# A change to a kernel

A Trainium2 kernel in raw Bass. Each change is traced through the code before it is run; then its result is given, and at the end why.

## The inputs

From the reference program:

~~~python
D_MODEL = 1024
BATCH = 1
SEQ = 256
DEPTH = 2
PLE_DIM = 256
NORM_EPS = 1e-6
N_EVEN = (DEPTH + 1) // 2
N_ODD = DEPTH // 2
CHUNK = 64
MIX_WIDTH = D_MODEL
GLA_HEADS = 4
GLA_DV = MIX_WIDTH // (2 * GLA_HEADS)
GLA_DK = GLA_DV // 2
GLA_GATE_RANK = 16
GLA_GATE_NORM = 16.0
RET_HEADS = 4
RET_DV = MIX_WIDTH // (2 * RET_HEADS)
RET_DK = RET_DV // 2
ROPE_BASE = 10000.0
EVEN_SPLIT_SIZES = (GLA_HEADS * GLA_DK, GLA_HEADS * GLA_DK, GLA_HEADS * GLA_DV, GLA_HEADS * GLA_DV, GLA_GATE_RANK, RET_HEADS * RET_DK, RET_HEADS * RET_DK, RET_HEADS * RET_DV, RET_HEADS * RET_DV)
EVEN_PROJ = sum(EVEN_SPLIT_SIZES)
POOL_WINDOWS = (2, 4, 8, 16)
POOL_GROUPS = 4
POOL_WIDTH = MIX_WIDTH // 2
POOL_GROUP_WIDTH = POOL_WIDTH // POOL_GROUPS
S5_H = 16
S5_P = 64
S5_WIDTH = MIX_WIDTH - POOL_WIDTH
S5_GROUPS = S5_WIDTH // S5_H
DT_MIN = 1e-3
DT_MAX = 1e-1
PEER_HEADS = 8
PEER_NKEYS = 128
PEER_EXPERTS = PEER_NKEYS * PEER_NKEYS
PEER_TOPK = 16
PEER_DKEY = 256
PEER_BLOCK = 128
~~~

The reference program's inputs, by name, type and shape:

~~~text
x: float32 [1, 256, 1024]
p: float32 [2, 1, 256, 256]
positions: int32 [256]
norm_mix_w: float32 [2, 1024]
norm_ffn_w: float32 [2, 1024]
norm_ple_w: float32 [2, 1024]
final_norm_w: float32 [1024]
ev_w_in: float32 [1, 1024, 3088]
ev_gla_w_up: float32 [1, 16, 256]
ev_gla_b_up: float32 [1, 256]
ev_gla_norm_w: float32 [1, 128]
ev_ret_norm_w: float32 [1, 512]
ev_w_out: float32 [1, 1024, 1024]
od_w_in: float32 [1, 1024, 1024]
od_pool_w: float32 [1, 4, 128, 128]
od_pool_scale: float32 [1, 512]
od_s5_a_re: float32 [1, 32, 64]
od_s5_a_im: float32 [1, 32, 64]
od_s5_log_dt: float32 [1, 32]
od_s5_b_re: float32 [1, 32, 64, 16]
od_s5_b_im: float32 [1, 32, 64, 16]
od_s5_c_re: float32 [1, 32, 16, 64]
od_s5_c_im: float32 [1, 32, 16, 64]
od_s5_d: float32 [1, 32, 16]
od_s5_w_glu: float32 [1, 512, 512]
od_s5_b_glu: float32 [1, 512]
od_w_out: float32 [1, 1024, 1024]
peer_w_q: float32 [2, 1024, 2048]
peer_sub_keys: float32 [2, 8, 2, 128, 128]
peer_u: float32 [2, 16384, 1024]
peer_v: float32 [2, 16384, 1024]
ple_w_proj: float32 [2, 256, 1024]
ple_w_gate: float32 [2, 1024, 1024]
~~~

## The kernel

This version passes the check below. Parts that the changes do not touch are left out, as marked.

~~~python
from contextlib import ExitStack
import numpy as np
import concourse.bass as bass
from concourse import mybir
ALU = mybir.AluOpType
ACT = mybir.ActivationFunctionType
F32 = mybir.dt.float32
F32R = mybir.dt.float32r
I32 = mybir.dt.int32
U32 = mybir.dt.uint32
AX_X = mybir.AxisListType.X
P = 128
SEQ = 256
NB = SEQ // P
D = 1024
DC = D // P
DEPTH = 2
EPS = 1e-6
CHUNK = 64
HEADS = 8
HD = 64
PAIRS = HEADS // 2
GATE_RANK = 16
GATE_NORM = 16.0
NKEYS = 128
TOPK = 16
PH = 8
HP = 2 * PH
PLE = 256
# ... lines 30 to 35 stand in the diff
C1 = 6.28125
C2 = float(np.float32(TWO_PI - C1))
C3 = float(np.float32(TWO_PI - C1 - C2))
PI_LOW = 3.1415925
LOWEST = -3.4e38
OUTPUTS = []
# ... lines 42 to 71 left out
    for half in range(2):
# ... lines 73 to 81 left out
NUMBER = {name: n for n, (name, _) in enumerate(OUTPUTS)}
RANK = {name: sum(t == taker for _, t in OUTPUTS[:n]) for n, (name, taker) in enumerate(OUTPUTS)}
CONST = {}
def constants():
# ... lines 86 to 89 left out
    scale = HD ** -0.5
# ... lines 91 to 103 left out
        ("time", np.tile(t, (P, 1))),
# ... lines 105 to 110 left out
    return (np.concatenate([a for _, a in parts], axis=1).astype(np.float32),
            np.tile(count.reshape(1, -1), (P, 1)).astype(np.float32))
NCONST = constants()[0].shape[1]
COL = {}
for _name, _w in (("mix0", 8), ("ffn0", 8), ("ple0", 8), ("mix1", 8), ("ffn1", 8), ("ple1", 8), ("bup", 2),
                  ("pscale", 4), ("dskip", 4), ("bglu", 4), ("are", 16), ("aim", 16), ("ldt", 16)):
    _at = sum(w for _, w in COL.values())
    COL[_name] = (_at, _w)
# ... lines 119 to 125 stand in the diff
        def sem(name):
            return ctx.enter_context(nc.semaphore(name))
        banks = [ctx.enter_context(nc.psum_tensor(f"bank{i}", [P, 512], F32)) for i in range(8)]
        big = sb("big", [P, 32768])
        raw = sb("raw", [P, 4096])
        halves = sb("halves", [P, 9216], F32R)
        h = sb("h", [P, NB, D])
        xnT = sb("xnT", [P, DC, SEQ])
# ... lines 134 to 138 left out
        def C(name):
            a, b = CONST[name]
            return cst[:, a:b]
        def K(name, i=0, n=None):
            a, w = COL[name]
            return col[:, a + i:a + (i + n if n else w)]
        def region(base, a, n):
            return base[:, a:a + n]
# ... lines 147 to 149 left out
        s_const = sem("const_loaded")
        s_x = sem("x_loaded")
        s_row = sem("rows_loaded")
        s_up = sem("wup_loaded")
# ... lines 154 to 164 stand in the diff
        pe_out = sem("pe_output")
        taken = {"act": sem("act_took"), "dve": sem("dve_took")}
# ... lines 167 to 201 left out
        s_uh = sem("u_high_ready")
        s_ul = sem("u_low_ready")
        s_uused = sem("u_halves_used")
        s_vh = sem("v_high_ready")
        s_vl = sem("v_low_ready")
        s_vused = sem("v_halves_used")
        s_gelu = sem("gelu_ready")
        s_pm = sem("gated_product")
        s_pf = sem("gated_high_ready")
# ... lines 211 to 217 stand in the diff
        s_xst = sem("s5_states_ready")
        s_xused = sem("s5_states_used")
        s_z = sem("s5_z_ready")
        s_mt = sem("s5_out_ready")
        s_fin = sem("final_ready")
        count = {}
        def done(eng, ins, s):
            count[s] = count.get(s, 0) + 1
            ins.then_inc(s, 1)
            eng.wait_ge(s, count[s])
        def took(eng, ins, who):
            done(eng, ins, taken[who])
        def output(pe, name):
            n = NUMBER[name]
            if n >= 8:
                before, taker = OUTPUTS[n - 8]
                pe.wait_ge(taken[taker], RANK[before] + 1)
            return banks[n % 8]
        def arrive(eng, name):
            eng.wait_ge(pe_out, NUMBER[name] + 1)
            return banks[NUMBER[name] % 8]
        def ready(eng, name):
            eng.wait_ge(taken[dict(OUTPUTS)[name]], RANK[name] + 1)
        wring = [region(big, 4096 * i, 4096).rearrange("p (c n) -> p c n", c=DC) for i in range(3)]
        at = [12288]
        def place(n):
            a = at[0]
# ... lines 245 to 257 stand in the diff
        SGf = place(2048)
# ... lines 259 to 264 left out
        STATE = place(1536).rearrange("p (n q e) -> p n q e", n=3, q=PAIRS)
# ... lines 266 to 269 left out
        trig = [place(64) for _ in range(6)]
        qraw = place(512).rearrange("p (q t) -> p q t", q=2)
# ... lines 272 to 299 stand in the diff
        CAND = region(big, 26624, 2048).rearrange("p (h c) -> p h c", h=PH)
        EQ = region(big, 28672, 2048)
# ... lines 302 to 313 left out
        assert AHEAD % 4 == 0
        LOADS = AHEAD // 4 * 2 + (NKEYS - AHEAD) // 2
# ... lines 316 to 322 stand in the diff
            turns = (stop - start) // n
            with eng.Fori(0, turns) as it:
                for k in range(n):
                    body(it * n + (start + k), it + (start + k) // n, (start + k) % n)
            for b in range(start + turns * n, stop):
                body(b, b // n, b % n)
# ... lines 329 to 333 left out
        def _(sp):
            sp.dma_start(h[:, :, :], x).then_inc(s_x, 16)
            sp.dma_start(cst[:, :], consts).then_inc(s_const, 16)
            sp.dma_start(col[:, :], cols).then_inc(s_const, 16)
            sp.dma_start(posi[:, :], pos).then_inc(s_const, 16)
            sp.dma_start(wra, w_ra).then_inc(s_wra, 16)
            sp.dma_start(wup, w_up).then_inc(s_up, 16)
            for g in range(3):
                sp.dma_start(wring[g], w_even[g]).then_inc(s_win[g], 16)
            sp.dma_start(mix_row, rows[:, 0:D]).then_inc(s_row, 16)
            for g in range(3, 6):
                sp.wait_ge(pe_out, NUMBER[("kaT", "va.1", "ga.1")[g - 3]] + 1)
                sp.dma_start(wring[g % 3], w_even[g]).then_inc(s_win[g % 3], 16)
# ... lines 347 to 369 stand in the diff
                    sp.dma_start(slot[k], table[layer, bass.ds(b, 1)].rearrange("o p n -> p (o n)")).then_inc(s_raw[k], 16)
# ... lines 371 to 374 left out
                def load_both(b, h_, s):
                    load_u(b + 1, 1 - s)
                    load_v(b, s)
# ... lines 378 to 383 left out
                load(u_tab, AHEAD, 0, s_vl, 2 * b0 + 2 * (AHEAD - 3))
                load(u_tab, AHEAD + 1, 1, s_vl, 2 * b0 + 2 * (AHEAD - 2))
# ... lines 386 to 397 stand in the diff
            sp.wait_ge(s_out, 16)
        @block.tensor
        def _(pe):
            def emit(name, ins):
                ins.then_inc(pe_out, 1)
# ... lines 403 to 411 left out
            def product(o, pairs):
                for i, (a, b) in enumerate(pairs):
                    last = pe.matmul(o, a, b, start=(i == 0), stop=(i == len(pairs) - 1))
                return last
# ... lines 416 to 421 left out
            pe.wait_ge(s_const, 48)
# ... lines 423 to 485 left out
            for i in range(4):
# ... lines 487 to 489 left out
                def dst(p, hh):
# ... lines 491 to 517 left out
            tokens_by("mix0", MT, lambda c: wout0[c // 4][:, c % 4, :])
# ... lines 519 to 525 stand in the diff
                        for q in range(2):
# ... lines 527 to 533 stand in the diff
                        for q in range(2):
                            last = pe.matmul(o[:, 256 * q:256 * q + 256], wpool[:, 2 * m + q, :], PM[:, 2 * m + q, :],
                                             start=True, stop=True)
                        emit("pmT", last)
                    pe.wait_ge(s_s5, 32)
                    ready(pe, "udT.1")
                    for half in range(2):
# ... lines 541 to 547 left out
                        pe.wait_ge(s_xst, half + 1)
                        pe.wait_ge(s_c, 1)
# ... lines 550 to 559 left out
                    pe.wait_ge(s_z, 1)
# ... lines 561 to 566 left out
                    ready(pe, "pmT.1")
                    pe.wait_ge(s_mt, 1)
# ... lines 569 to 580 stand in the diff
                for i in range(8):
# ... lines 582 to 588 left out
                def hidden(b, s, bank_free, hi=uh, lo=ul):
                    after(pe, bank_free, b + (b0 - 1))
                    for half in range(2):
                        pe.wait_ge(s_ul, b * 2 + (2 * b0 + half + 1))
# ... lines 593 to 599 left out
                def gated(b, s, first=False, final=False, hi=vh, lo=vl):
                    pe.wait_ge(s_p, b + (b0 + 1))
                    for hf in range(2):
                        pe.wait_ge(s_vl, b * 2 + (2 * b0 + hf + 1))
# ... lines 604 to 643 left out
                both(AHEAD - 1, None, (AHEAD - 1) % 2)
# ... lines 645 to 651 stand in the diff
        def _(act):
            def step(ins):
                done(act, ins, a_step)
# ... lines 655 to 662 left out
            act.activation(trig[2], trig[0], ACT.Sin).then_inc(s_rope_sin, 1)
            act.activation(trig[3], trig[0], ACT.Sin, scale=0.5).then_inc(s_rope_sin, 1)
# ... lines 665 to 675 left out
            act.activation(gl, gd, ACT.Exp).then_inc(s_ge, 1)
            act.activation(gz, gd, ACT.Exp, scale=-1.0).then_inc(s_ge, 1)
            act.activation(ge, ge, ACT.Exp).then_inc(s_ge, 1)
            act.activation(sm(16, 8), gg.rearrange("p (q n i) -> p (q n) i", q=2, i=CHUNK)[:, :, CHUNK - 1],
# ... lines 680 to 685 stand in the diff
                    copy_out(f"{name}.{B}", dst)
# ... lines 687 to 699 left out
            for i in range(4):
                B, c0 = i // 2, 4 * (i % 2)
                o = arrive(act, f"oT.{i}")
                took(act, act.activation(MT[:, c0:c0 + 4, B * P:(B + 1) * P],
# ... lines 704 to 717 stand in the diff
                        copy_out(f"udT.{m}", UD[:, 2 * m:2 * m + 2, :].rearrange("p c t -> p (c t)"))
                    for m in range(2):
                        o = arrive(act, f"pmT.{m}")
# ... lines 721 to 738 stand in the diff
                            else:
                                step(ins)
                norm_rstd(1 + 3 * layer)
                ready(act, f"xnT{1 + 3 * layer}.3")
                if layer:
                    act.wait_ge(s_uused, 2 * NKEYS * layer)
# ... lines 745 to 751 left out
                def high(b, k, turn, parts, signal, used, back):
                    act.wait_ge(s_raw[k], turn * 16 + 16 * (LOADS * layer + 1))
                    for half in range(2):
                        after(act, used, b * 2 + (2 * b0 + half + 1 - 2 * back))
                        act.activation(parts[half], slot[k][:, 512 * half:512 * half + 512], ACT.Copy).then_inc(signal, 1)
# ... lines 757 to 783 left out
                def second_rows(g, k, before):
# ... lines 785 to 791 left out
                    act.activation(rows_, rows_.bitcast(F32), ACT.Relu, scale=-1.0, bias=1.0).then_inc(s_second, 1)
                def gates_out(g, k):
                    act.activation(W[:, AHEAD:NKEYS, bass.ds(g * 4, 4)],
                                   banks[k][:, :].rearrange("p (t b) -> p b t", t=4)[:, AHEAD:NKEYS, :],
                                   ACT.Copy).then_inc(s_wsb, 1)
# ... lines 797 to 808 left out
                act.wait_ge(s_vused, 2 * b0 + 2 * (AHEAD - 1))
# ... lines 810 to 814 left out
                def u_gelu_v(b, h_, s):
                    high_u(b + 1, h_ + s, 1 - s)
                    gelu_v(b, h_, s)
# ... lines 818 to 823 stand in the diff
        @block.gpsimd
        def _(pool):
            for B in range(NB):
                ready(pool, f"sT.{B}")
                for p in range(2):
# ... lines 829 to 834 stand in the diff
                    for half in range(2):
                        pool.wait_ge(s_uh, b * 2 + (2 * NKEYS * layer + half + 1))
                        pool.tensor_tensor(lo[half], slot[k][:, 512 * half:512 * half + 512], hi[half].bitcast(F32),
                                           ALU.subtract).then_inc(s_ul, 1)
                over_b(pool, low_u, 0, AHEAD, 4)
                ready(pool, f"routes{layer}.1")
                def distances(g, k, first):
                    if not first:
                        pool.wait_ge(s_wps, g + (NG * layer - 3))
                    pool.tensor_tensor(OH2[:, k % 4, :, :], C("iota").unsqueeze(1).to_broadcast([P, 4, NKEYS]),
                                       routesT[:, 1, bass.ds(g * 4, 4)].unsqueeze(2).to_broadcast([P, 4, NKEYS]),
                                       ALU.subtract).then_inc(s_far, 1)
                for g in range(4):
                    distances(g, g, True)
# ... lines 849 to 854 stand in the diff
                done(dve, ins, v_step)
            def bcast(ap, shape, axis):
                return ap.unsqueeze(axis).to_broadcast(shape)
# ... lines 858 to 880 left out
            def reduce_angle(ang, k):
                step(dve.tensor_scalar(k, ang, 1.0 / TWO_PI, ROUND, ALU.mult, ALU.add))
                step(dve.tensor_scalar(k, k, -ROUND, None, ALU.add))
                for c in (C1, C2, C3):
                    step(dve.scalar_tensor_tensor(out=ang, in0=k, scalar=-c, in1=ang, op0=ALU.mult, op1=ALU.add))
                return dve.tensor_scalar(ang, ang, PI_LOW, -PI_LOW, ALU.min, ALU.max)
# ... lines 887 to 920 left out
            done(dve, dve.tensor_tensor(QT[:, 0:2, :], qraw, gate3[0], ALU.mult), s_qt)
# ... lines 922 to 927 stand in the diff
                ready(dve, f"qkb.{B}")
# ... lines 929 to 946 left out
            for q in range(2):
                ins = dve.tensor_tensor(QI[:, 2 + q, :].rearrange("p (n i) -> p n i", i=CHUNK),
# ... lines 949 to 959 left out
            for n in range(3):
# ... lines 961 to 963 left out
                else:
                    for q in range(PAIRS):
                        dec = sm(16 + 4 * q + n, 1) if q < 2 else sm(72 + q - 2, 1)
                        ins = dve.scalar_tensor_tensor(out=STATE[:, n, q, :], in0=STATE[:, n - 1, q, :], scalar=dec,
# ... lines 968 to 973 left out
            for B in range(NB):
# ... lines 975 to 977 left out
                ins = dve.tensor_tensor(v, v, bcast(sm(80, 4), [P, 4, P], 2), ALU.subtract)
# ... lines 979 to 991 left out
            step(dve.tensor_tensor(O, O, bcast(mix_row, [P, NB, D], 1), ALU.mult))
            done(dve, dve.tensor_tensor(Of, Of, SGf, ALU.mult), s_oready)
# ... lines 994 to 1067 stand in the diff
                            for ri in range(2):
# ... lines 1069 to 1082 stand in the diff
                            else:
# ... lines 1084 to 1090 stand in the diff
                done(dve, dve.tensor_tensor(xl, xnT[:, :, :], xh.bitcast(F32), ALU.subtract), s_xl)
                idx = tk[0].bitcast(U32).rearrange("p (g k) -> p g k", g=HP)
# ... lines 1093 to 1148 left out
                def onehots(g, k, first):
                    if not first:
                        dve.wait_ge(s_wps, g + (NG * layer - 3))
                    for t in range(4):
                        ins = dve.tensor_scalar(OH1[:, k % 4, t, :], iota, routesT[:, 0, bass.ds(g * 4 + t, 1)],
# ... lines 1154 to 1221 left out
def kernel(x, p, positions, norm_mix_w, norm_ffn_w, norm_ple_w, final_norm_w,
# ... lines 1223 to 1228 left out
    def arr(a):
        return np.asarray(a)
    def tiles(a):
        a = arr(a)
        return a.reshape(-1, P, a.shape[-1]).transpose(1, 0, 2)
# ... lines 1234 to 1239 left out
    consts, counts = constants()
# ... lines 1241 to 1245 left out
    s5_b = np.zeros((4, 2, 16, 4, 2, 2, HD), np.float32)
    s5_c = np.zeros((2, HD, 2, S5_TILES, 2, 16), np.float32)
# ... lines 1248 to 1253 left out
    data = {
        "consts": consts, "counts": counts.reshape(P, 4, SEQ), "cols": cols, "rows": np.tile(rows, (P, 1)),
        "pos": arr(positions).reshape(NB, P).T,
# ... lines 1257 to 1272 stand in the diff
    args = {n[3:]: nc.dram_tensor(n, a.shape, mybir.dt.from_np(a.dtype), kind="ExternalInput").ap()
# ... lines 1274 to 1278 left out
~~~

## The check

Each version is built for the chip and then run in the instruction-level simulator with its race detector on. The run must end, and the outputs must be finite and agree with the reference within bounds. A version can fail by a data race, a semaphore race, a deadlock, NaN or inf, wrong values, a read of memory that it has not written, or a refusal by the build. The simulator fills memory that was never written with NaN and refuses most reads of bytes that still belong to an earlier tile.

## Change 1, to the kernel above

~~~diff
--- before.py
+++ after.py
@@ -30,6 +30,8 @@
 S5_TILES = 16
 AHEAD = 40
 NG = SEQ // 4
+PLE_FROM = 48
+ODD_FROM = 98
 WINDOWS = (2, 4, 8, 16)
 TWO_PI = 2.0 * np.pi
 ROUND = 1.5 * 2.0 ** 23
@@ -119,7 +121,7 @@
 NCOL = sum(w for _, w in COL.values())
 SITES = ("mix0", "ffn0", "ple0", "mix1", "ffn1", "ple1")
 def program(nc, consts, counts, cols, rows, pos, x, pT, w_even, w_ra, w_up, w_out0, w_odd, w_pool, s5_b, s5_c,
-            w_glu, w_out1, w_q, keys, u_tab, v_tab, w_ple, w_gate, out):
+            w_glu, w_out1, w_q, keys, u_tab, v_tab, w_ple, out):
     with ExitStack() as ctx:
         def sb(name, shape, dt=F32):
             return ctx.enter_context(nc.sbuf_tensor(name, shape, dt))
@@ -154,11 +156,12 @@
         s_win = [sem(f"w_even_loaded{i}") for i in range(3)]
         s_wra = sem("w_ra_loaded")
         s_wout = sem("w_out_loaded")
-        s_wq = sem("w_q_loaded")
+        s_wq = [sem(f"w_q_loaded{i}") for i in range(4)]
         s_keys = sem("keys_loaded")
         s_ple = sem("ple_loaded")
         s_odd = sem("w_odd_loaded")
         s_s5 = sem("s5_loaded")
+        s_counts = sem("window_counts_loaded")
         s_late = sem("glu_pool_loaded")
         s_raw = [sem(f"table_slot_loaded{i}") for i in range(4)]
         s_out = sem("out_stored")
@@ -211,7 +214,9 @@
         s_p = sem("gated_ready")
         s_par_a = sem("s5_par_act")
         s_par_v = sem("s5_par_dve")
-        s_ang = sem("s5_angle_ready")
+        s_coef = sem("s5_coefficients_ready")
+        p_step = sem("pool_step")
+        s_ang = sem("s5_angles_ready")
         s_sin = sem("s5_sin_ready")
         s_c = sem("s5_c_ready")
         s_pool = sem("pooled_ready")
@@ -245,13 +250,13 @@
             at[0] += n
             assert at[0] <= 32768, at[0]
             return region(big, a, n)
-        mix_row = place(1024)
-        wup = place(256)[0:GATE_RANK, :]
-        wra = place(128).rearrange("p (c n) -> p c n", c=DC)
         QT = place(1024).rearrange("p (q t) -> p q t", q=PAIRS)
         KT = place(1024).rearrange("p (q t) -> p q t", q=PAIRS)
         QI = place(1024).rearrange("p (q t) -> p q t", q=PAIRS)
         KI = place(1024).rearrange("p (b f) -> p b f", b=NB)
+        mix_row = place(1024)
+        wup = place(256)[0:GATE_RANK, :]
+        wra = place(128).rearrange("p (c n) -> p c n", c=DC)
         Vf = place(2048)
         V = Vf.rearrange("p (b f) -> p b f", b=NB)
         MT = Vf.rearrange("p (c t) -> p c t", c=DC)
@@ -272,28 +277,28 @@
         kraw = place(512).rearrange("p (q t) -> p q t", q=2)
         wout0 = [w.rearrange("p c n -> p (c n)").rearrange("p (c n) -> p c n", c=4) for w in wring[0:2]]
         wout1 = [raw[:, :].rearrange("p (c n) -> p c n", c=4), region(big, 8192, 4096).rearrange("p (c n) -> p c n", c=4)]
-        wodd = region(big, 0, 8192).rearrange("p (c n) -> p c n", c=DC)
-        wglu = region(big, 0, 2048).rearrange("p (c n) -> p c n", c=4)
-        wpool = region(big, 2048, 512).rearrange("p (g n) -> p g n", g=4)
-        SGL = region(big, 2560, 1024).rearrange("p (c t) -> p c t", c=4)
-        PM = region(big, 3584, 1024).rearrange("p (c t) -> p c t", c=4)
-        P1 = region(big, 4608, 1024).rearrange("p (c t) -> p c t", c=4)
-        P2 = region(big, 5632, 1024).rearrange("p (c t) -> p c t", c=4)
-        INV = region(big, 6656, 1024).rearrange("p (c t) -> p c t", c=4)
-        cosE = region(big, 8192, 2048).rearrange("p (j t) -> p j t", j=8)
-        sinE = region(big, 10240, 2048).rearrange("p (j t) -> p j t", j=8)
-        VS = region(big, 12288, 4096)
-        YS = region(big, 16384, 4096)
-        WS = region(big, 20480, 4096)
-        s5b = region(big, 24576, 1024).rearrange("p (q r n) -> p q r n", q=4, r=2)
-        s5c = region(big, 25600, 1024).rearrange("p (r j n) -> p r j n", r=2, j=S5_TILES)
-        s5d = region(big, 26624, 1024).rearrange("p (r j n) -> p r j n", r=2, j=S5_TILES)
-        UC = region(big, 27648, 1024).rearrange("p (c t) -> p c t", c=4)
-        UD = region(big, 28672, 1024).rearrange("p (c t) -> p c t", c=4)
-        MT1 = region(big, 29696, 2048).rearrange("p (c t) -> p c t", c=DC)
-        Z = region(big, 31744, 1024).rearrange("p (c t) -> p c t", c=4)
-        YD = SGL
-        wq = region(big, 0, 16384).rearrange("p (c n) -> p c n", c=DC)
+        cosE = region(big, 0, 4096).rearrange("p (j t) -> p j t", j=S5_TILES)
+        VS = region(big, 4096, 4096)
+        YS = region(big, 8192, 4096)
+        ANG = region(big, 12800, 4096)
+        sinE = ANG.rearrange("p (j t) -> p j t", j=S5_TILES)
+        wodd = region(big, 16896, 8192).rearrange("p (c n) -> p c n", c=DC)
+        WS = region(big, 16896, 4096)
+        wglu = region(big, 20992, 2048).rearrange("p (c n) -> p c n", c=4)
+        wpool = region(big, 23040, 512).rearrange("p (g n) -> p g n", g=4)
+        PM = region(big, 23552, 1024).rearrange("p (c t) -> p c t", c=4)
+        s5b = region(big, 25088, 1024).rearrange("p (q r n) -> p q r n", q=4, r=2)
+        s5c = region(big, 26112, 1024).rearrange("p (r j n) -> p r j n", r=2, j=S5_TILES)
+        s5d = region(big, 27136, 1024).rearrange("p (r j n) -> p r j n", r=2, j=S5_TILES)
+        s5t = region(big, 28160, 512).rearrange("p (j n) -> p j n", n=32)
+        MT1 = region(big, 28672, 2048).rearrange("p (c t) -> p c t", c=DC)
+        INV = MT1[:, 4:8, :]
+        UC = region(big, 30720, 1024).rearrange("p (c t) -> p c t", c=4)
+        UD = region(big, 31744, 1024).rearrange("p (c t) -> p c t", c=4)
+        P1, P2 = xnT[:, 0:4, :], xnT[:, 4:8, :]
+        Z, SGL = P1, P2
+        wq = [[region(big, a, 4096).rearrange("p (c n) -> p c n", c=DC) for a in places]
+              for places in ((8192, 12288, 0, 4096), (0, 12288, 4096, 20480))]
         qT = region(big, 16384, 4096).rearrange("p (g t) -> p g t", g=HP)
         SC = region(big, 20480, 4096).rearrange("p (b g k) -> p b g k", b=NB, g=HP)
         keysT = region(big, 24576, 2048).rearrange("p (g k) -> p g k", g=HP)
@@ -316,7 +321,7 @@
         wgate = region(big, 0, 8192).rearrange("p (c n) -> p c n", c=DC)
         wple = region(big, 8192, 2048).rearrange("p (c n) -> p c n", c=2)
         pTs = region(big, 10240, 512).rearrange("p (c t) -> p c t", c=2)
-        GT = region(big, 12288, 2048).rearrange("p (b f) -> p b f", b=NB)
+        GT = region(big, 10752, 2048).rearrange("p (b f) -> p b f", b=NB)
         def sm(i, n):
             return small[:, i:i + n]
         def over_b(eng, body, start, stop, n=2):
@@ -347,23 +352,36 @@
             for i in range(2):
                 sp.wait_ge(pe_out, NUMBER[("qkb.1", "vb.1")[i]] + 1)
                 sp.dma_start(wout0[i], w_out0[:, 4 * i:4 * i + 4, :]).then_inc(s_wout, 16)
+            def load_wq(layer, g):
+                sp.dma_start(wq[layer][g], w_q[layer, g]).then_inc(s_wq[g], 16)
+            sp.wait_ge(pe_out, NUMBER["gb.1"] + 1)
+            load_wq(0, 0)
+            sp.wait_ge(pe_out, NUMBER["o.3"] + 1)
+            load_wq(0, 1)
             for layer in range(DEPTH):
                 if layer:
-                    sp.wait_ge(taken["dve"], RANK["ple0.3"] + 1)
-                    sp.dma_start(wodd, w_odd).then_inc(s_odd, 16)
-                    sp.dma_start(s5b, s5_b).then_inc(s_s5, 16)
-                    sp.dma_start(s5c, s5_c).then_inc(s_s5, 16)
+                    sp.wait_ge(s_ul, 2 * NKEYS)
+                    sp.wait_ge(s_vl, 2 * NKEYS)
                     sp.dma_start(wout1[0], w_out1[:, 0:4, :]).then_inc(s_wout, 16)
+                    sp.wait_ge(pe_out, NUMBER["xnT3.3"] + 1)
+                    sp.dma_start(INV, counts).then_inc(s_counts, 16)
                     sp.wait_ge(pe_out, NUMBER["udT.1"] + 1)
+                    sp.dma_start(wpool, w_pool).then_inc(s_late, 16)
                     sp.dma_start(wglu, w_glu).then_inc(s_late, 16)
-                    sp.dma_start(wpool, w_pool).then_inc(s_late, 16)
-                    sp.dma_start(INV, counts).then_inc(s_late, 16)
                     sp.wait_ge(s_xst, 2)
                     sp.dma_start(wout1[1], w_out1[:, 4:8, :]).then_inc(s_wout, 16)
+                    load_wq(1, 0)
+                    load_wq(1, 1)
+                    sp.wait_ge(pe_out, NUMBER["ys.1"] + 1)
+                    load_wq(1, 2)
+                    sp.wait_ge(pe_out, NUMBER["glu.1"] + 1)
+                    load_wq(1, 3)
+                else:
+                    sp.wait_ge(pe_out, NUMBER["mix0.3"] + 1)
+                    load_wq(0, 2)
+                    load_wq(0, 3)
+                sp.dma_start(keysT, keys[layer]).then_inc(s_keys, 16)
                 sp.wait_ge(pe_out, NUMBER[f"mix{layer}.3"] + 1)
-                for q in range(2):
-                    sp.dma_start(wq[:, 4 * q:4 * q + 4, :], w_q[layer, :, 4 * q:4 * q + 4, :]).then_inc(s_wq, 16)
-                sp.dma_start(keysT, keys[layer]).then_inc(s_keys, 16)
                 b0 = NKEYS * layer
                 def load(table, b, k, written, count):
                     after(sp, written, count)
@@ -386,12 +404,31 @@
                 load(v_tab, AHEAD, 2, s_vl, 2 * b0 + 2 * (AHEAD - 1))
                 load_u(AHEAD + 2, 0)
                 load(v_tab, AHEAD + 1, 3, s_vl, 2 * b0 + 2 * AHEAD)
-                over_b(sp, load_both, AHEAD + 2, NKEYS - 1)
+                def load_and_ple(b, q, k):
+                    load_both(b, None, k % 2)
+                    if k == 0:
+                        sp.dma_start(big[:, bass.ds((q - PLE_FROM // 4) * D, D)],
+                                     w_ple[layer, bass.ds(q - PLE_FROM // 4, 1)].rearrange("o p n -> p (o n)")
+                                     ).then_inc(s_ple, 16)
+                def load_and_odd(b, h_, s):
+                    load_both(b, h_, s)
+                    if s == 0:
+                        sp.dma_start(big[:, bass.ds((h_ - ODD_FROM // 2) * D + 16896, D)],
+                                     w_odd[bass.ds(h_ - ODD_FROM // 2, 1)].rearrange("o p n -> p (o n)")
+                                     ).then_inc(s_odd, 16)
+                over_b(sp, load_both, AHEAD + 2, PLE_FROM)
+                over_b(sp, load_and_ple, PLE_FROM, PLE_FROM + 40, 4)
+                sp.dma_start(pTs, pT[layer]).then_inc(s_ple, 16)
+                if layer == 0:
+                    over_b(sp, load_both, PLE_FROM + 40, ODD_FROM)
+                    over_b(sp, load_and_odd, ODD_FROM, ODD_FROM + 16)
+                    sp.dma_start(s5c, s5_c).then_inc(s_s5, 16)
+                    load_both(ODD_FROM + 16, None, 0)
+                    sp.dma_start(s5b, s5_b).then_inc(s_s5, 16)
+                    over_b(sp, load_both, ODD_FROM + 17, NKEYS - 1)
+                else:
+                    over_b(sp, load_both, PLE_FROM + 40, NKEYS - 1)
                 load_v(NKEYS - 1, 1)
-                sp.wait_ge(s_p, NKEYS * (layer + 1))
-                sp.dma_start(wgate, w_gate[layer]).then_inc(s_ple, 16)
-                sp.dma_start(wple, w_ple[layer]).then_inc(s_ple, 16)
-                sp.dma_start(pTs, pT[layer]).then_inc(s_ple, 16)
             sp.dma_start(final_row, rows[:, D:2 * D]).then_inc(s_row, 16)
             sp.wait_ge(s_fin, 2)
             sp.dma_start(out, xs).then_inc(s_out, 16)
@@ -519,7 +556,7 @@
             for layer in range(DEPTH):
                 if layer:
                     transpose_norm(3)
-                    pe.wait_ge(s_odd, 16)
+                    pe.wait_ge(s_odd, 16 * DC)
                     for m in range(4):
                         name = ("ucT.0", "ucT.1", "udT.0", "udT.1")[m]
                         o = output(pe, name)
@@ -527,7 +564,7 @@
                             f = 256 * m + P * q
                             last = product(o[:, 256 * q:256 * q + 256], [(wodd[:, c, f:f + P], xnT[:, c, :]) for c in range(DC)])
                         emit(name, last)
-                    pe.wait_ge(s_late, 48)
+                    pe.wait_ge(s_late, 32)
                     pe.wait_ge(s_pool, 1)
                     for m in range(2):
                         o = output(pe, f"pmT.{m}")
@@ -569,12 +606,13 @@
                     pe.wait_ge(s_wout, 64)
                     tokens_by("mix1", MT1, lambda c: wout1[c // 4][:, c % 4, :])
                 transpose_norm(1 + 3 * layer)
-                pe.wait_ge(s_wq, 32 * (layer + 1))
                 for m in range(8):
+                    if m % 2 == 0:
+                        pe.wait_ge(s_wq[m // 2], 16 * (layer + 1))
                     o = output(pe, f"q{layer}.{m}")
                     for q in range(2):
-                        f = 256 * m + P * q
-                        last = product(o[:, 256 * q:256 * q + 256], [(wq[:, c, f:f + P], xnT[:, c, :]) for c in range(DC)])
+                        f = 256 * (m % 2) + P * q
+                        last = product(o[:, 256 * q:256 * q + 256], [(wq[layer][m // 2][:, c, f:f + P], xnT[:, c, :]) for c in range(DC)])
                     emit("q", last)
                 pe.wait_ge(s_keys, 16 * (layer + 1))
                 ready(pe, f"q{layer}.7")
@@ -645,7 +683,7 @@
                 over_b(pe, both, AHEAD, NKEYS - 1)
                 gated(NKEYS - 1, 1, final=True)
                 transpose_norm(2 + 3 * layer)
-                pe.wait_ge(s_ple, 48 * (layer + 1))
+                pe.wait_ge(s_ple, 16 * 11 * (layer + 1))
                 tokens_by(f"gate{layer}", xnT, lambda c: wgate[:, c, :])
                 tokens_by(f"ple{layer}", pTs, lambda c: wple[:, c, :], n=2)
         @block.scalar
@@ -680,6 +718,13 @@
                            ACT.Exp).then_inc(s_ge, 1)
             act.wait_ge(s_ge, 4)
             act.activation(gg, gg, ACT.Exp).then_inc(s_ge, 1)
+            act.wait_ge(s_const, 48)
+            done(act, act.activation(sm(100, 16), K("ldt"), ACT.Exp), s_par_a)
+            act.wait_ge(s_par_v, 2)
+            done(act, act.activation(sm(148, 16), sm(116, 16), ACT.Exp), s_par_a)
+            act.wait_ge(s_par_v, 3)
+            done(act, act.activation(sm(164, 16), sm(132, 16), ACT.Sin), s_par_a)
+            done(act, act.activation(sm(180, 16), sm(132, 16), ACT.Sin, scale=0.5), s_par_a)
             for name in ("qkb", "vb", "gb"):
                 for B in range(NB):
                     dst = {"qkb": QKB[:, B, :], "vb": V[:, B, 512:1024], "gb": SG[:, B, 512:1024]}[name]
@@ -704,14 +749,11 @@
                                          o[:, :].rearrange("p (c t) -> p c t", c=4), ACT.Copy), "act")
             for layer in range(DEPTH):
                 if layer:
-                    act.wait_ge(s_const, 48)
-                    done(act, act.activation(sm(100, 16), K("ldt"), ACT.Exp), s_par_a)
-                    act.wait_ge(s_par_v, 2)
-                    done(act, act.activation(sm(148, 16), sm(116, 16), ACT.Exp), s_par_a)
-                    act.wait_ge(s_par_v, 3)
-                    done(act, act.activation(sm(164, 16), sm(132, 16), ACT.Sin), s_par_a)
-                    done(act, act.activation(sm(180, 16), sm(132, 16), ACT.Sin, scale=0.5), s_par_a)
                     norm_rstd(3)
+                    step(act.activation(cosE.rearrange("p j t -> p (j t)"), ANG, ACT.Sin, scale=0.5))
+                    done(act, act.activation(ANG, ANG, ACT.Sin), s_sin)
+                    step(act.activation(cosE, cosE, ACT.Square))
+                    done(act, act.activation(cosE, cosE, ACT.Copy, scale=-2.0, bias=1.0), s_sin)
                     for m in range(2):
                         copy_out(f"ucT.{m}", UC[:, 2 * m:2 * m + 2, :].rearrange("p c t -> p (c t)"))
                     for m in range(2):
@@ -721,18 +763,12 @@
                         step(act.activation(MT1[:, 2 * m, :], o[:, 0:256], ACT.Copy, scale=K("pscale", 2 * m, 1)))
                         took(act, act.activation(MT1[:, 2 * m + 1, :], o[:, 256:512], ACT.Copy,
                                                  scale=K("pscale", 2 * m + 1, 1)), "act")
-                    for half in range(2):
-                        act.wait_ge(s_ang, half + 1)
-                        ang = YS[:, 0:2048]
-                        act.activation(sinE.rearrange("p j t -> p (j t)"), ang, ACT.Sin).then_inc(s_sin, 1)
-                        act.activation(cosE.rearrange("p j t -> p (j t)"), ang, ACT.Sin, scale=0.5).then_inc(s_sin, 1)
                     ready(act, "ys.1")
-                    done(act, act.activation(Z.rearrange("p c t -> p (c t)"), YD.rearrange("p c t -> p (c t)"),
-                                             ACT.Gelu), s_z)
+                    done(act, act.activation(Z, Z, ACT.Gelu), s_z)
                     for m in range(2):
                         o = arrive(act, f"glu.{m}")
                         for q in range(2):
-                            ins = act.activation(P1[:, 2 * m + q, :], o[:, 256 * q:256 * q + 256], ACT.Sigmoid,
+                            ins = act.activation(SGL[:, 2 * m + q, :], o[:, 256 * q:256 * q + 256], ACT.Sigmoid,
                                                  bias=K("bglu", 2 * m + q, 1))
                             if q:
                                 took(act, ins, "act")
@@ -818,6 +854,8 @@
                 over_b(act, u_gelu_v, AHEAD, NKEYS - 1)
                 gelu_v(NKEYS - 1, NKEYS // 2 - 1, 1)
                 norm_rstd(2 + 3 * layer)
+                if layer == 0:
+                    act.wait_ge(s_ang, 4)
                 for i in range(4):
                     copy_out(f"gate{layer}.{i}", GT[:, i // 2, 512 * (i % 2):512 * (i % 2) + 512], func=ACT.Sigmoid)
             norm_rstd(6)
@@ -829,6 +867,46 @@
                     v = ST[CHUNK * p:CHUNK * p + CHUNK, B, 0:4, :]
                     done(pool, pool.affine_select(out=v, in_=v, compare_op=ALU.is_ge, fill=0.0, base=0,
                                                   pattern=[[0, 4], [1, CHUNK]], channel_multiplier=-1), s_masked_p)
+            def step(ins):
+                done(pool, ins, p_step)
+            def s5_angles():
+                pool.wait_ge(s_p, 66)
+                pool.wait_ge(s_coef, 1)
+                k, kc = region(big, 10752, 1024), region(big, 11776, 1024)
+                for i in range(4):
+                    a = ANG[:, 1024 * i:1024 * i + 1024]
+                    step(pool.tensor_tensor(a.rearrange("p (j t) -> p j t", j=4),
+                                            C("time").unsqueeze(1).to_broadcast([P, 4, SEQ]),
+                                            sm(132 + 4 * i, 4).unsqueeze(2).to_broadcast([P, 4, SEQ]), ALU.mult))
+                    step(pool.tensor_scalar(k, a, 1.0 / TWO_PI, ROUND, ALU.mult, ALU.add))
+                    step(pool.tensor_scalar(k, k, -ROUND, None, ALU.add))
+                    for c in (C1, C2, C3):
+                        step(pool.tensor_scalar(kc, k, -c, None, ALU.mult))
+                        step(pool.tensor_tensor(a, a, kc, ALU.add))
+                    done(pool, pool.tensor_scalar(a, a, PI_LOW, -PI_LOW, ALU.min, ALU.max), s_ang)
+            def s5_output_map():
+                pool.wait_ge(s_p, 112)
+                pool.wait_ge(s_s5, 32)
+                cre, cim, ncre, ncim = [sm(i, 16).unsqueeze(2).to_broadcast([P, S5_TILES, 32])
+                                        for i in (276, 292, 460, 476)]
+                step(pool.tensor_tensor(s5t, s5c[:, 1, :, :], cim, ALU.mult))
+                step(pool.tensor_tensor(s5d[:, 0, :, :], s5c[:, 0, :, :], cre, ALU.mult))
+                step(pool.tensor_tensor(s5d[:, 0, :, :], s5d[:, 0, :, :], s5t, ALU.subtract))
+                step(pool.tensor_tensor(s5t, s5c[:, 0, :, :], ncim, ALU.mult))
+                step(pool.tensor_tensor(s5d[:, 1, :, :], s5c[:, 1, :, :], ncre, ALU.mult))
+                done(pool, pool.tensor_tensor(s5d[:, 1, :, :], s5d[:, 1, :, :], s5t, ALU.add), s_c)
+            def pooling():
+                ready(pool, "udT.1")
+                pool.wait_ge(s_counts, 16)
+                src, dst = UC, P1
+                for k, w in enumerate((1, 2, 4, 8)):
+                    step(pool.tensor_copy(dst[:, k:4, 0:w], src[:, k:4, 0:w]))
+                    step(pool.tensor_tensor(dst[:, k:4, w:SEQ], src[:, k:4, w:SEQ], src[:, k:4, 0:SEQ - w], ALU.add))
+                    src, dst = dst, (P2 if dst is P1 else P1)
+                for g in range(4):
+                    s_ = P1 if g % 2 == 0 else P2
+                    step(pool.tensor_tensor(PM[:, g, :], s_[:, g, :], INV[:, g, :], ALU.mult))
+                done(pool, pool.tensor_tensor(PM, PM, UC, ALU.subtract), s_pool)
             for layer in range(DEPTH):
                 def low_u(b, q, k):
                     hi, lo = halves_of[k % 2]
@@ -849,6 +927,10 @@
                 with pool.Fori(1, NG // 4) as it:
                     for k in range(4):
                         distances(it * 4 + k, k, False)
+                if layer == 0:
+                    s5_angles()
+                    s5_output_map()
+                    pooling()
         @block.vector
         def _(dve):
             def step(ins):
@@ -922,6 +1004,30 @@
             done(dve, dve.tensor_tensor(KT[:, 0:2, :], kraw, gate3[1], ALU.mult), s_qt)
             done(dve, dve.tensor_tensor(QI[:, 0:2, :], qraw, gate3[2], ALU.mult), s_qt)
             done(dve, dve.tensor_tensor(kraw, kraw, gate3[3], ALU.mult), s_qt)
+            dve.wait_ge(s_par_a, 1)
+            done(dve, dve.tensor_tensor(sm(116, 16), K("are"), sm(100, 16), ALU.mult), s_par_v)
+            done(dve, dve.tensor_tensor(sm(132, 16), K("aim"), sm(100, 16), ALU.mult), s_par_v)
+            done(dve, reduce_angle(sm(132, 16), sm(196, 16)), s_par_v)
+            dve.wait_ge(s_par_a, 4)
+            step(dve.tensor_tensor(sm(180, 16), sm(180, 16), sm(180, 16), ALU.mult))
+            step(dve.tensor_scalar(sm(180, 16), sm(180, 16), -2.0, 1.0, ALU.mult, ALU.add))
+            step(dve.tensor_tensor(sm(212, 16), sm(148, 16), sm(180, 16), ALU.mult))
+            step(dve.tensor_scalar(sm(212, 16), sm(212, 16), -1.0, None, ALU.add))
+            step(dve.tensor_tensor(sm(228, 16), sm(148, 16), sm(164, 16), ALU.mult))
+            step(dve.tensor_tensor(sm(244, 16), K("are"), K("are"), ALU.mult))
+            step(dve.tensor_tensor(sm(260, 16), K("aim"), K("aim"), ALU.mult))
+            step(dve.tensor_tensor(sm(244, 16), sm(244, 16), sm(260, 16), ALU.add))
+            step(dve.reciprocal(sm(244, 16), sm(244, 16)))
+            step(dve.tensor_tensor(sm(276, 16), sm(212, 16), K("are"), ALU.mult))
+            step(dve.tensor_tensor(sm(260, 16), sm(228, 16), K("aim"), ALU.mult))
+            step(dve.tensor_tensor(sm(276, 16), sm(276, 16), sm(260, 16), ALU.add))
+            step(dve.tensor_tensor(sm(276, 16), sm(276, 16), sm(244, 16), ALU.mult))
+            step(dve.tensor_tensor(sm(292, 16), sm(228, 16), K("are"), ALU.mult))
+            step(dve.tensor_tensor(sm(260, 16), sm(212, 16), K("aim"), ALU.mult))
+            step(dve.tensor_tensor(sm(292, 16), sm(292, 16), sm(260, 16), ALU.subtract))
+            step(dve.tensor_tensor(sm(292, 16), sm(292, 16), sm(244, 16), ALU.mult))
+            step(dve.tensor_scalar(sm(460, 16), sm(276, 16), -1.0, None, ALU.mult))
+            done(dve, dve.tensor_scalar(sm(476, 16), sm(292, 16), -1.0, None, ALU.mult), s_coef)
             sinr, cosr = trig[2], trig[3]
             tmp = SQf = STATE.rearrange("p n q e -> p (n q e)")
             for B in range(NB):
@@ -994,74 +1100,20 @@
             add_to_h("mix0")
             for layer in range(DEPTH):
                 if layer:
-                    dve.wait_ge(s_par_a, 1)
-                    done(dve, dve.tensor_tensor(sm(116, 16), K("are"), sm(100, 16), ALU.mult), s_par_v)
-                    done(dve, dve.tensor_tensor(sm(132, 16), K("aim"), sm(100, 16), ALU.mult), s_par_v)
-                    done(dve, reduce_angle(sm(132, 16), sm(196, 16)), s_par_v)
-                    dve.wait_ge(s_par_a, 4)
-                    step(dve.tensor_tensor(sm(180, 16), sm(180, 16), sm(180, 16), ALU.mult))
-                    step(dve.tensor_scalar(sm(180, 16), sm(180, 16), -2.0, 1.0, ALU.mult, ALU.add))
-                    step(dve.tensor_tensor(sm(212, 16), sm(148, 16), sm(180, 16), ALU.mult))
-                    step(dve.tensor_scalar(sm(212, 16), sm(212, 16), -1.0, None, ALU.add))
-                    step(dve.tensor_tensor(sm(228, 16), sm(148, 16), sm(164, 16), ALU.mult))
-                    step(dve.tensor_tensor(sm(244, 16), K("are"), K("are"), ALU.mult))
-                    step(dve.tensor_tensor(sm(260, 16), K("aim"), K("aim"), ALU.mult))
-                    step(dve.tensor_tensor(sm(244, 16), sm(244, 16), sm(260, 16), ALU.add))
-                    step(dve.reciprocal(sm(244, 16), sm(244, 16)))
-                    step(dve.tensor_tensor(sm(276, 16), sm(212, 16), K("are"), ALU.mult))
-                    step(dve.tensor_tensor(sm(260, 16), sm(228, 16), K("aim"), ALU.mult))
-                    step(dve.tensor_tensor(sm(276, 16), sm(276, 16), sm(260, 16), ALU.add))
-                    step(dve.tensor_tensor(sm(276, 16), sm(276, 16), sm(244, 16), ALU.mult))
-                    step(dve.tensor_tensor(sm(292, 16), sm(228, 16), K("are"), ALU.mult))
-                    step(dve.tensor_tensor(sm(260, 16), sm(212, 16), K("aim"), ALU.mult))
-                    step(dve.tensor_tensor(sm(292, 16), sm(292, 16), sm(260, 16), ALU.subtract))
-                    step(dve.tensor_tensor(sm(292, 16), sm(292, 16), sm(244, 16), ALU.mult))
                     norm(3)
-                    dve.wait_ge(s_s5, 32)
-                    cre = bcast(sm(276, 16), [P, S5_TILES, 32], 2)
-                    cim = bcast(sm(292, 16), [P, S5_TILES, 32], 2)
-                    ta = WS[:, 0:512].rearrange("p (j n) -> p j n", n=32)
-                    step(dve.tensor_tensor(ta, s5c[:, 1, :, :], cim, ALU.mult))
-                    step(dve.tensor_tensor(s5d[:, 0, :, :], s5c[:, 0, :, :], cre, ALU.mult))
-                    step(dve.tensor_tensor(s5d[:, 0, :, :], s5d[:, 0, :, :], ta, ALU.subtract))
-                    step(dve.tensor_tensor(ta, s5c[:, 0, :, :], cim, ALU.mult))
-                    step(dve.tensor_tensor(s5d[:, 1, :, :], s5c[:, 1, :, :], cre, ALU.mult))
-                    step(dve.tensor_tensor(s5d[:, 1, :, :], s5d[:, 1, :, :], ta, ALU.add))
-                    done(dve, dve.tensor_scalar(s5d[:, 1, :, :], s5d[:, 1, :, :], -1.0, None, ALU.mult), s_c)
-                    def angles(half):
-                        a3 = YS[:, 0:2048].rearrange("p (j t) -> p j t", j=8)
-                        step(dve.tensor_tensor(a3, bcast(C("time"), [P, 8, SEQ], 1),
-                                               bcast(sm(132 + 8 * half, 8), [P, 8, SEQ], 2), ALU.mult))
-                        done(dve, reduce_angle(YS[:, 0:2048], YS[:, 2048:4096]), s_ang)
-                    angles(0)
-                    ready(dve, "ucT.1")
-                    dve.wait_ge(s_late, 48)
-                    src, dst = UC, P1
-                    for k, w in enumerate((1, 2, 4, 8)):
-                        step(dve.tensor_copy(dst[:, k:4, 0:w], src[:, k:4, 0:w]))
-                        step(dve.tensor_tensor(dst[:, k:4, w:SEQ], src[:, k:4, w:SEQ], src[:, k:4, 0:SEQ - w], ALU.add))
-                        src, dst = dst, (P2 if dst is P1 else P1)
-                    for g in range(4):
-                        s_ = P1 if g % 2 == 0 else P2
-                        step(dve.tensor_tensor(PM[:, g, :], s_[:, g, :], INV[:, g, :], ALU.mult))
-                    done(dve, dve.tensor_tensor(PM, PM, UC, ALU.subtract), s_pool)
                     v4 = VS.rearrange("p (r j t) -> p r j t", r=2, j=8)
                     y4 = YS.rearrange("p (r j t) -> p r j t", r=2, j=8)
                     w4 = WS.rearrange("p (r j t) -> p r j t", r=2, j=8)
                     for half in range(2):
-                        if half:
-                            angles(1)
-                        dve.wait_ge(s_sin, 2 * half + 2)
-                        c2 = cosE.rearrange("p j t -> p (j t)")
-                        step(dve.tensor_tensor(c2, c2, c2, ALU.mult))
-                        step(dve.tensor_scalar(c2, c2, -2.0, 1.0, ALU.mult, ALU.add))
+                        if half == 0:
+                            dve.wait_ge(s_sin, 2)
                         m1 = WS[:, 0:512].rearrange("p (r t) -> p r t", r=2)
                         m2 = WS[:, 512:1024].rearrange("p (r t) -> p r t", r=2)
                         for j in range(8):
                             o = arrive(dve, f"bu.{8 * half + j}")
                             b3 = o[:, :].rearrange("p (r t) -> p r t", r=2)
-                            step(dve.tensor_tensor(m1, b3, bcast(cosE[:, j, :], [P, 2, SEQ], 1), ALU.mult))
-                            took(dve, dve.tensor_tensor(m2, b3, bcast(sinE[:, j, :], [P, 2, SEQ], 1), ALU.mult), "dve")
+                            step(dve.tensor_tensor(m1, b3, bcast(cosE[:, 8 * half + j, :], [P, 2, SEQ], 1), ALU.mult))
+                            took(dve, dve.tensor_tensor(m2, b3, bcast(sinE[:, 8 * half + j, :], [P, 2, SEQ], 1), ALU.mult), "dve")
                             step(dve.tensor_tensor(v4[:, 0, j, :], m1[:, 0, :], m2[:, 1, :], ALU.add))
                             step(dve.tensor_tensor(v4[:, 1, j, :], m1[:, 1, :], m2[:, 0, :], ALU.subtract))
                             mag = sm(148 + 8 * half + j, 1).to_broadcast([P, SEQ])
@@ -1069,14 +1121,16 @@
                                 ins = dve.tensor_tensor_scan(y4[:, ri, j, :], mag, v4[:, ri, j, :], 0.0, ALU.mult, ALU.add)
                                 step(ins)
                         for ri in range(2):
-                            step(dve.tensor_tensor(v4[:, ri, :, :], y4[:, ri, :, :], cosE, ALU.mult))
-                            step(dve.tensor_tensor(w4[:, ri, :, :], y4[:, ri, :, :], sinE, ALU.mult))
+                            step(dve.tensor_tensor(v4[:, ri, :, :], y4[:, ri, :, :], cosE[:, 8 * half:8 * half + 8, :], ALU.mult))
+                            step(dve.tensor_tensor(w4[:, ri, :, :], y4[:, ri, :, :], sinE[:, 8 * half:8 * half + 8, :], ALU.mult))
                         step(dve.tensor_tensor(v4[:, 0, :, :], v4[:, 0, :, :], w4[:, 1, :, :], ALU.subtract))
                         done(dve, dve.tensor_tensor(v4[:, 1, :, :], v4[:, 1, :, :], w4[:, 0, :, :], ALU.add), s_xst)
+                        if half == 0:
+                            dve.wait_ge(s_pool, 1)
                         o = arrive(dve, f"ys.{half}")
                         for q in range(2):
                             f = 2 * half + q
-                            ins = dve.scalar_tensor_tensor(out=YD[:, f, :], in0=UD[:, f, :], scalar=K("dskip", f, 1),
+                            ins = dve.scalar_tensor_tensor(out=Z[:, f, :], in0=UD[:, f, :], scalar=K("dskip", f, 1),
                                                            in1=o[:, 256 * q:256 * q + 256], op0=ALU.mult, op1=ALU.add)
                             if q:
                                 took(dve, ins, "dve")
@@ -1084,7 +1138,7 @@
                                 step(ins)
                     dve.wait_ge(s_z, 1)
                     ready(dve, "glu.1")
-                    done(dve, dve.tensor_tensor(MT1[:, 4:8, :], Z, P1, ALU.mult), s_mt)
+                    done(dve, dve.tensor_tensor(MT1[:, 4:8, :], Z, SGL, ALU.mult), s_mt)
                     add_to_h("mix1")
                 norm(1 + 3 * layer)
                 dve.wait_ge(s_xh, layer + 1)
@@ -1257,16 +1311,15 @@
         "x": arr(x)[0].reshape(NB, P, D).transpose(1, 0, 2),
         "pT": arr(p)[:, 0].transpose(0, 2, 1).reshape(DEPTH, 2, P, SEQ).transpose(0, 2, 1, 3),
         "w_even": np.stack([tiles(g) for g in groups]), "w_ra": tiles(r_a), "w_up": arr(ev_gla_w_up)[0],
-        "w_out0": tiles(arr(ev_w_out)[0]), "w_odd": tiles(arr(od_w_in)[0]),
+        "w_out0": tiles(arr(ev_w_out)[0]), "w_odd": arr(od_w_in)[0].reshape(DC, P, D),
         "w_pool": arr(od_pool_w)[0].transpose(1, 0, 2),
         "s5_b": s5_b.reshape(P, 4, 2, P), "s5_c": s5_c.reshape(P, 2, S5_TILES, 32),
         "w_glu": tiles(arr(od_s5_w_glu)[0]), "w_out1": tiles(arr(od_w_out)[0]),
-        "w_q": np.stack([tiles(w) for w in arr(peer_w_q)]),
+        "w_q": np.stack([np.stack([tiles(g) for g in np.split(w, 4, axis=1)]) for w in arr(peer_w_q)]),
         "keys": arr(peer_sub_keys).reshape(DEPTH, HP, NKEYS, P).transpose(0, 3, 1, 2),
         "u_tab": arr(peer_u).reshape(DEPTH, NKEYS, NKEYS, DC, P).transpose(0, 2, 4, 3, 1).reshape(DEPTH, NKEYS, P, D),
         "v_tab": arr(peer_v).reshape(DEPTH, NKEYS, NKEYS, D).transpose(0, 2, 1, 3),
-        "w_ple": np.stack([tiles(w) for w in arr(ple_w_proj)]),
-        "w_gate": np.stack([tiles(w) for w in arr(ple_w_gate)]),
+        "w_ple": np.concatenate([arr(ple_w_gate).reshape(DEPTH, DC, P, D), arr(ple_w_proj).reshape(DEPTH, 2, P, D)], 1),
     }
     data = {f"in_{n}": np.ascontiguousarray(a) for n, a in data.items()}
     nc = bacc.Bacc("TRN2", target_bir_lowering=False, num_devices=1)
~~~

### Trace

1. The diff, in order.
- Constants `PLE_FROM = 48`, `ODD_FROM = 98`; `w_gate` leaves the argument list.
- Semaphores: `s_wq` becomes four; `s_counts`, `s_coef`, `p_step` are new.
- Layout of `big`: QT/KT/QI/KI move to 12288..16384 and `mix_row`, `wup`, `wra` behind them. The S5 buffers are re-placed, P1/P2/Z/SGL become `xnT`, `wq` becomes eight views, GT moves to 10752.
- SP: early `load_wq`, gate/ple rows, `w_odd` and s5 loads inside the table loop; the waits on `s_p` and on `ple0.3` go.
- PE: new counts for `s_odd`, `s_late`, `s_wq`, `s_ple`.
- ACT: S5 parameter exps and sines move early; sine and cosine are taken for 16 tiles at once.
- Pool: `s5_angles`, `s5_output_map`, `pooling`.
- DVE: coefficients move early; angles, map and pooling go.
- Host: `w_odd`, `w_q`, `w_ple` are reshaped.

2. Early parameters. Could ACT and DVE block each other? ACT does `sm(100)` (`s_par_a` 1) and waits `s_par_v` 2. DVE waits `s_par_a` 1, then gives `s_par_v` 1, 2, 3. ACT gives 2, 3, 4 and DVE waits 4. ACT needs DVE only for instructions that depend on `s_par_a` 1, and DVE's `qkb` wait comes after the block. No cycle is printed. `K("are")` is covered by ACT's `s_const` 48 through `s_par_a`. Within columns 100..308, `sm(148, 16)` must now last from mixer 0 to layer 1, and `sm(132, 16)`, `sm(276, 16)` and `sm(292, 16)` until Pool has read them; 460..492 are new. The width of `small` and some of its other users are left out.

3. `load_wq` for layer 0. Group 0 goes to 8192 (`wring[2]`) after `gb.1`. That ring slot held `w_even[5]`, loaded after `ga.1`, so `gb` is its reader by the order of names. Group 1 goes to 12288..16384, exactly QT, KT, QI, KI (four times 1024), after `o.3`. Does DVE still need something there? The later line `bcast(mix_row, ...)` reads `mix_row`, now at 16384, outside. The emission of the `o` outputs is left out; by the Trainium skill's TensorE page matmuls complete in program order, so `o.3` covers earlier PE reads. Groups 2 and 3 replace `wout0` after `mix0.3`. PE waits `s_wq[m // 2]` at 16, and at 32 in layer 1; one DMA each. Closed.

4. Loads inside the loop. `W[:, AHEAD:NKEYS, ...]` has shape [NKEYS, SEQ], 128 × 256 = 32768. Its definition is left out, but the size equals `big`, so W[b] plausibly covers columns 256b..256b+256.
- `load_and_ple`: n = 4, start 48. First trip q = 12, columns 0..1024, b 0..3, while SP is at b = 48. Middle trip q = 17, b 20..23, at 68. Last trip q = 21, columns 9216..10240, b 36..39, at 84. The visible pattern of `load` calls waits for the v split about two blocks back, and the v halves wait for PE's use, so the consumer lags SP by a few blocks; 45 or more separate them.
- `pTs` is b 40, 41, at SP 88.
- `load_and_odd`: h_ = 49..56, SP b 98..112; row i covers b 66+4i..69+4i, last 94..97 at SP 112.
- `s5c` at 26112 is b 102..105, after SP 113. `s5b` at 25088 is b 98..101, after 114. The margins are 8 or more.

5. Does every block load once? 42..47, 48..87, 88..97, 98..113, 114, then `over_b(115, 127)`: 6 turns, k = 0 gives b = 115, s = 115 % 2 = 1; k = 1 gives 116, s = 0; the last is 126. Layer 1: 88..126, 19 turns and the leftover 126 with s = 0. `load_v(127, 1)` ends both. Closed.

6. Counts. `s_ple`: 10 rows + pTs = 11 × 16 = 176 a layer, matching `16 * 11 * (layer + 1)`. `s_odd`: 8 × 16 = 128. `s_s5`: 32. `s_late`: wpool and wglu, 32. Each wait is for the full total of the DMAs sharing its semaphore.

7. Pool in layer 0. `s_p` 66 releases b 0..65, 66 × 256 = 16896, the end of ANG; k and kc at 10752..12800 lie below. `s_p` 112 gives 28672, the end of `s5t`. GT (10752..12800) overlaps k and kc; ACT waits `s_ang` 4, and four `done` calls supply it. Each Pool instruction of the angles and the map waits on its own completion, through `step` or `done`. No operand is in PSUM. The map: s5d[0] = c0·cre − c1·cim; s5d[1] = c0·(−cim) + c1·(−cre), the old negated sum. Equal.

8. ACT tables. cosE (0..4096) overwrites `wgate` after `norm_rstd(3)`, which needs the ple0 result and so the gate0 matmuls. ANG was awaited at `s_ang` 4. sin(a/2) is taken before the in-place sin(a); square and −2x+1 follow. `s_sin` reaches 2, DVE's wait. All 16 tiles exist, so `cosE[:, 8 * half + j, :]` stays in range.

9. Pooling and xnT. P1 is written after `ready(pool, "udT.1")`, so the wodd matmuls that read xnT are complete. INV loads after `xnT3.3`, and Pool waits `s_counts` 16. PM at 23552 lies in dead `wodd`. DVE writes Z (= P1) only after `s_pool` 1; SGL (= P2) follows `s_z`. INV shares MT1[4:8], which DVE writes after `s_pool`. Closed.

10. WS at 16896 overlaps `wodd`. DVE first writes m1 after `arrive(dve, "bu.0")`, behind udT.1 on PE. wglu and wpool load after udT.1. WS ends at 20992, where wglu begins. Closed.

11. Layer 1 weights. After `s_xst` 2, DVE has finished cosE, sinE, YS and WS, so 0, 12288 and 8192 are free. 4096 (VS) is loaded after `ys.1`, 20480 (WS tail, wglu, wpool, PM) after `glu.1`, with pmT earlier on PE. keysT at 24576..26624 replaces s5b and part of s5c: bu matmuls and the Pool map are over. `wout1[0]` in `raw` waits for `s_ul` and `s_vl` at 256, all layer-0 reads of the slots; table loads of layer 1 still wait `mix1.3`. Deadlock? PE's pmT needs Pool, Pool needs INV and udT.1, SP gives INV after `xnT3.3`. No cycle.

12. The removed `s_p` wait also stood before the `final_row` load. SP now reaches it after `load_v(127, 1)`, with up to a few blocks of W unread. If `final_row` lay in the last columns of `big` this would be a race; its definition is left out, so this stays open. The same holds for norm scratch against ANG and `wodd`, though INV's wait on `xnT3.3` suggests its place was considered.

13. Host. Rows of `w_odd` and `w_ple` of shape [P, D] match wodd[:, c] and wgate[:, c]; the two proj rows land at 8192, `wple`. `np.split(w, 4, axis=1)` gives 512 columns a group, 8 × 512 = 4096, indexed `256 * (m % 2) + P * q`. The dynamic SBUF destination of a DMA is new in form; its bounds (last end 10240, and 25088) hold.

14. No printed line yields a fault. The riskiest new accesses are the in-loop writes into W's space, closed by the block lag of step 4 and by `s_p` 66 and 112. What remains are unseen places: `final_row`, norm scratch and the columns of `small`. The forecast is a pass.

Verdict before the run: it passes the check (chance of passing: 75 in 100).

### Result

The version passed the check.

## Why change 1 passed

A near version failed with a data race:

~~~text
RaceCondition: Single-core race (core 0)
WRITE(raw) without proper synchronization with prior op READ(raw) which is Activation instruction #889, but this WRITE is only synchronized with Activation instructions through #888. The current op is SDMA packets on HWDGE queue of SP (qSPDynamicHW) engines 0,1,2,3,4,5,6,7,8,9,10,11,12,13,14,15 (#297 on engine 0).
Prior Instruction I-3703 : ACT Activation wait:S[u_halves_used]>=253 out=[dt.float32r@halves_set+4096:[[9216, 128], [1, 512]]] in=[dt.float32@raw_set+1024:[[4096, 128], [1, 512]], 0, 1, 0] func=ActivationFunctionType.Copy  update:S[u_high_ready]++1
[cut]
~~~

From that version to this one:

~~~diff
--- before.py
+++ after.py
@@ -361,4 +361,6 @@
             for layer in range(DEPTH):
                 if layer:
+                    sp.wait_ge(s_ul, 2 * NKEYS)
+                    sp.wait_ge(s_vl, 2 * NKEYS)
                     sp.dma_start(wout1[0], w_out1[:, 0:4, :]).then_inc(s_wout, 16)
                     sp.wait_ge(pe_out, NUMBER["xnT3.3"] + 1)
@@ -749,5 +751,4 @@
                 if layer:
                     norm_rstd(3)
-                    act.wait_ge(s_ang, 4)
                     step(act.activation(cosE.rearrange("p j t -> p (j t)"), ANG, ACT.Sin, scale=0.5))
                     done(act, act.activation(ANG, ANG, ACT.Sin), s_sin)
@@ -854,4 +855,6 @@
                 gelu_v(NKEYS - 1, NKEYS // 2 - 1, 1)
                 norm_rstd(2 + 3 * layer)
+                if layer == 0:
+                    act.wait_ge(s_ang, 4)
                 for i in range(4):
                     copy_out(f"gate{layer}.{i}", GT[:, i // 2, 512 * (i % 2):512 * (i % 2) + 512], func=ACT.Sigmoid)
~~~

The easiest place to break is `wout1[0]`, which is all of `raw`: the four table slots. Before the change, SP waited `sp.wait_ge(taken["dve"], RANK["ple0.3"] + 1)` ahead of that load, behind all of layer 0. The change removes that wait; with nothing in its place SP would run straight on from `load_v(NKEYS - 1, 1)`. The slots may then still be in use, because ACT copies them into the high halves and the low halves are taken from them afterwards.

The near version lacked `sp.wait_ge(s_ul, 2 * NKEYS)` and `sp.wait_ge(s_vl, 2 * NKEYS)`. Its message names an SP queue write of `raw` against an ACT Copy reading 512 columns at `raw_set+1024`, which updates `u_high_ready` after waiting `u_halves_used` at 253. With `b * 2 + (2 * b0 + half + 1 - 2 * back)`, block 127, half 0 and back 1 give 253, so it is likely the last U block.

For the first `AHEAD` blocks, Pool's `low_u` waits `s_uh` before it reads the same slot and raises `s_ul`, twice a block. The producer for the later blocks, 127 among them, is left out, but PE's `hidden` waits `s_ul` at `b * 2 + (2 * b0 + half + 1)`, which is two a block. So 256 is the whole of layer 0, and it covers both U readers if the later low halves also wait `s_uh`; `s_vl` does the same for V, whose producer is left out too. The rule is the code's and the message's: a DMA write over a buffer that other engines read must be ordered after their last reads, here by waits on semaphores that those readers lead to.

The trace in hindsight. The forecast was right. Step 11 decided it: it ties `wout1[0]` in `raw` to `s_ul` and `s_vl` at 256, the very order the near version lacked. Step 3 rested on left-out emissions, step 4 on the undefined `W` and the unseen `after` helper, step 8 on the waits inside `norm_rstd(3)`, and step 11 on the left-out producers of `s_ul` past block `AHEAD` and of `s_vl`. The open doubts of steps 2 and 12 about `small`, `final_row` and the norm scratch are settled for the simulator by the pass, not for the chip.

To carry over. When a prefetch moves ahead of a late wait that stood for a whole layer, check that its destination is guarded by semaphores which every last reader of that buffer leads to, the readers of table slots included.
